# A change to a kernel

A Trainium2 kernel in raw Bass. Each change is traced through the code before it is run; then its result is given, and at the end why.

## The inputs

From the reference program:

~~~python
D_MODEL = 2048
BATCH = 1
SEQ = 1024
DEPTH = 1
DEC_BATCH = 8
DEC_SEQ = 16
PAST_LEN = 2048
CHUNK = 64
D_MIX = D_MODEL
D_GROUP = D_MIX // 4
ATT_HEADS = 8
ATT_DH = D_GROUP // ATT_HEADS
BAND = 8
REL_CLIP = 128
ML_HEADS = 4
ML_DH = D_GROUP // ML_HEADS
CONV_W = 3
S5_GROUP_CH = 16
S5_GROUPS = D_GROUP // S5_GROUP_CH
S5_STATE = 64
NORM_EPS = 1e-6
SPLITS = (D_GROUP,) * 4 + (D_GROUP,) * 5 + (2 * ML_HEADS,) + (D_GROUP,) * 4 + (D_GROUP,) * 2
D_IN = 15 * D_GROUP + 2 * ML_HEADS
kernel_name = "hybrid_streaming_encoder_step"
~~~

The reference program's inputs, by name, type and shape:

~~~text
x_prompt: float32 [1, 1024, 2048]
x_sample: float32 [8, 16, 2048]
cache_attn_k: float32 [1, 8, 512, 8, 64]
cache_attn_v: float32 [1, 8, 512, 8, 64]
state_mlstm_C: float32 [1, 8, 4, 128, 128]
state_mlstm_n: float32 [1, 8, 4, 128]
state_mlstm_m: float32 [1, 8, 4]
state_conv: float32 [1, 8, 2, 512]
state_s5_re: float32 [1, 8, 32, 64]
state_s5_im: float32 [1, 8, 32, 64]
norm_g: float32 [1, 2048]
w_in: float32 [1, 2048, 7688]
w_out: float32 [1, 2048, 2048]
attn_rel_bias: float32 [1, 8, 257]
mlstm_b_if: float32 [1, 8]
conv_w: float32 [1, 3, 512]
s5_A_re: float32 [1, 32, 64]
s5_A_im: float32 [1, 32, 64]
s5_log_dt: float32 [1, 32]
s5_B_re: float32 [1, 32, 64, 16]
s5_B_im: float32 [1, 32, 64, 16]
s5_C_re: float32 [1, 32, 16, 64]
s5_C_im: float32 [1, 32, 16, 64]
s5_D: float32 [1, 512]
s5_w_glu: float32 [1, 512, 512]
s5_b_glu: float32 [1, 512]
final_norm_g: float32 [2048]
~~~

## The kernel

This version passes the check below. Parts that the changes do not touch are left out, as marked.

~~~python
import concourse.bass as bass
from concourse import mybir
from contextlib import ExitStack
D = 2048
NP, NSTR, DT = 1024, 8, 16
NS = NSTR * DT
NT = NP + NS
TT = NT // 128
KT = D // 128
GC = NT // 3
BAND_KEYS = 640
SK = 512 + DT
LC = 8
NCP = NP // LC
NCS = NS // LC
NC = NCP + NCS
# ... lines 17 to 27 left out
NTILES = 60
def encoder_program(nc, x_all, x_t, w_in_t, w_gate, w_out_t, g_in, g_out, bias_p, bias_s, b_if, m_init,
# ... lines 30 to 38 left out
    AX = mybir.AxisListType.X
    ds = bass.ds
    def dram(name, shape):
        return nc.dram_tensor(name, shape, F, kind="Internal").ap()
    uT = dram("u_scratch", [NTILES, 128, NT])
# ... lines 44 to 49 stand in the diff
            return top.enter_context(nc.semaphore(name))
        def sb(stack, name, shape, dt=F):
            return stack.enter_context(nc.sbuf_tensor(name, shape, dt))
# ... lines 53 to 73 left out
        ident = sb(top, "ident", [128, 128])
# ... lines 75 to 81 left out
        PW = sb(top, "PW", [128, 2, LC + 1, 16])
        E1 = sb(top, "E1", [128, 2, 16])
        s5k = sb(top, "s5k", [128, 3, 16])
        G = top.enter_context(nc.psum_tensor("G", [128, 3, 512], F))
        X = top.enter_context(nc.psum_tensor("X", [128, 5, 512], F))
# ... lines 87 to 156 left out
        sk = sb(st3, "sk", [128, 4, NS])
        sv = sb(st3, "sv", [128, 4, NS])
# ... lines 159 to 179 stand in the diff
        WT = sb(st5, "WT", [128, 4, 128])
        wsk = sb(st5, "wsk", [128, 4, 128])
        vn1 = sb(st5, "vn1", [128, 4, 129])
        hn = sb(st5, "hn", [128, 4, 128])
        moz = sb(st5, "moz", [128, 2, 4, 128])
        md = sb(st5, "md", [128, 2, 4])
# ... lines 186 to 191 stand in the diff
        EM = sb(st5m, "EM", [128, 4, 128])
        CT = sb(st5m, "CT", [128, 4, 129])
        yb = sb(st5m, "yb", [128, 4, 128])
        st5m.close()
# ... lines 196 to 204 stand in the diff
        st6 = ExitStack()
        gl = sb(st6, "gl", [128, 4, NT])
# ... lines 207 to 272 left out
        s5_in = sem("s5_in")
# ... lines 274 to 277 left out
        ab_done = sem("ab_done")
        vt5_mm = sem("vt5_mm")
        k5_mm = sem("k5_mm")
# ... lines 281 to 292 stand in the diff
        d_done = sem("d_done")
        vn_mm, kn_mm, st_mm = (sem(n) for n in ("vn_mm", "kn_mm", "st_mm"))
# ... lines 295 to 305 left out
        zero_done = sem("zero_done")
        tq_in, c_in = sem("tq_in"), [sem("c_in0"), sem("c_in1")]
        ct_in, n_in_ct = [sem("ct_in0"), sem("ct_in1")], sem("n_in_ct")
        qm_done, wkm_done = sem("qm_done"), sem("wkm_done")
        tp_done, cu_mm, cn_mm = sem("tp_done"), sem("cu_mm"), sem("cn_mm")
# ... lines 311 to 316 left out
        wsm_done = sem("wsm_done")
# ... lines 318 to 362 left out
            return cv[:, f % 2] if f < 3 else cv[:, 2]
        def conv_read(f):
# ... lines 365 to 370 stand in the diff
            def __call__(self, ins):
                self.count += 1
                ins.then_inc(self.on, 1)
                self.eng.wait_ge(self.on, self.base + self.count)
# ... lines 375 to 404 left out
        def _(sp):
# ... lines 406 to 408 left out
            def store_u(T, j, evacs=None):
                sp.wait_ge(evac_done, evacs or 3 * T + j + 4)
                if isinstance(T, int) and T <= T_SU(3, 0):
                    sp.dma_start(uT[T].rearrange("p (i n) -> p i n", i=LC)[:, :, GC // LC * j:GC // LC * (j + 1)],
                                 ev[:, j].rearrange("p (i n) -> p i n", i=LC)).then_inc(u_stored[j], 16)
                else:
                    sp.dma_start(uT[T, :, GC * j:GC * j + GC], ev[:, j]).then_inc(u_stored[j], 16)
# ... lines 416 to 503 left out
            def attention(i, last):
                sp.wait_ge(ay_stored, 16 * i + 16)
                stored(4 + 4 * i + 3)
                sp.dma_start(az[:, :], uT[7 + 4 * i, :, 0:NP]).then_inc(z_in, 16)
                for g in range(8):
                    gemms(8 + 4 * i, g, 8, 4)
                    if g == 3 and last:
                        for n, dst in ((2, sv), (1, sk)):
                            sp.dma_start(dst[:, :, :], uT[T_ATT(0, n):T_ATT(3, n) + 1:4, :, NP:NT].rearrange("i p n -> p i n")).then_inc(ss_in, 16)
# ... lines 513 to 521 left out
            sp.wait_ge(s5c, S5_PREP)
# ... lines 523 to 531 left out
            for n, dst in ((0, sq), (3, sz)):
                sp.dma_start(dst[:, :, :], uT[T_ATT(0, n):T_ATT(3, n) + 1:4, :, NP:NT].rearrange("i p n -> p i n")).then_inc(ab_in, 16)
            sp.dma_start(sbias[:, :], bias_s).then_inc(ab_in, 16)
            def streams(i, last):
                for s in range(2):
# ... lines 537 to 541 left out
                    sp.dma_start(kv_new[i, s], uT[5 + 4 * i + s, :, 512:NT]).then_inc(kv_out, 16)
# ... lines 543 to 546 left out
            sp.wait_ge(sy_done, 9)
            for i in range(4):
# ... lines 549 to 564 stand in the diff
                             rows[:, :, ds(c * 128, 128)].rearrange("k h n -> (k h) n").unsqueeze(0).broadcast_to([128, 8, 128])).then_inc(mq_in[s], 16)
                for n, heads in enumerate((uT[20:24], uT[24:31:2], uT[25:32:2])):
# ... lines 567 to 594 stand in the diff
                else:
# ... lines 596 to 603 stand in the diff
                for s in range(2):
                    c = 2 * i + s
                    sp.wait_ge(my_done, c + 2)
                    for n in range(2):
                        sp.dma_start(moz[:, n], uT[32 + n:42 + n:3, :, ds(c * 128, 128)].rearrange("h p n -> p h n")).then_inc(mo_in, 16)
# ... lines 609 to 612 left out
                    sp.dma_start(yT[4:8, :, ds(c * 128, 128)].rearrange("h p n -> p h n"), yb[:, :, :]).then_inc(my_stored, 16)
# ... lines 614 to 618 left out
            for n in range(2):
                sp.dma_start(moz[:, n], uT[32 + n:42 + n:3, :, NP:NT].rearrange("h p n -> p h n")).then_inc(tq_in, 16)
# ... lines 621 to 624 left out
            sp.dma_start(cnat[:, 0], c_init[0]).then_inc(c_in[0], 16)
            sp.dma_start(ct8[0][:, :, 0:128], c_init_t[0]).then_inc(ct_in[0], 16)
            sp.dma_start(cnat[:, 1], c_init[1]).then_inc(c_in[1], 16)
            sp.dma_start(ct8[1][:, :, 0:128], c_init_t[1]).then_inc(ct_in[1], 16)
            for h in range(4):
# ... lines 630 to 634 left out
                sp.dma_start(c_stream[h], cnat[:, h % 2]).then_inc(c_out[h % 2], 16)
                if h < 2:
# ... lines 637 to 639 left out
                    sp.dma_start(cnat[:, h], c_init[h + 2]).then_inc(c_in[h], 16)
# ... lines 641 to 645 left out
            sp.dma_start(yT[4:8, :, NP:NT].rearrange("h p n -> p h n"), hn[:, :, :]).then_inc(my_stored, 16)
# ... lines 647 to 802 left out
        def _(pe):
            mm = nc.tensor.matmul
            tr = nc.tensor.transpose
# ... lines 806 to 826 left out
            def spread_rstd(p):
                bank = (None, X[:, 3], X[:, 4], G[:, 1])[p]
# ... lines 829 to 838 left out
            def gate_products(kk, j):
                gs_ = slice(GC * j, GC * j + GC)
                bank = X[0:16, min(j, 1), 0:GC]
# ... lines 842 to 886 left out
            def scores(i, g):
# ... lines 888 to 891 left out
                first = ak[:, 128 * k0:128 * k0 + min(n, 512)]
# ... lines 893 to 901 left out
            def attention(i, last_pair):
# ... lines 903 to 908 left out
                for g in range(8):
# ... lines 910 to 922 left out
                    for h in range(2):
                        for t in range(nk):
                            bk, c0 = pslot(h, t)
# ... lines 926 to 943 left out
            with pe.Fori(0, 4) as i:
                for s in range(2):
# ... lines 946 to 970 left out
                    tr(X[0:DT, 3, 0:128], sS[:, 512:SK], ident[:, :]).then_inc(pt_mm, 1)
# ... lines 972 to 987 left out
                    tr(X[:, 2, 0:128], sO, ident[:, :]).then_inc(so_mm, 1)
# ... lines 989 to 1041 stand in the diff
                waits()
                for h in range(4):
                    last = tr(X[:, 3, 128 * h:128 * h + 128], qkv[2][:, h], ident[:, :])
# ... lines 1045 to 1051 left out
            with pe.Fori(0, 4) as i:
                for s in range(2):
                    c = 2 * i + s
                    def waits():
                        pe.wait_ge(t1_done, 15)
# ... lines 1057 to 1095 left out
            for h in range(4):
# ... lines 1097 to 1103 left out
                for b in (0, 2, 4, 6, 1, 3, 5, 7):
                    pair = slice(32 * (b // 2), 32 * (b // 2) + 32)
# ... lines 1106 to 1118 stand in the diff
            pe.wait_ge(cu_done, 4)
            for h in range(4):
                last = tr(X[:, 1, 128 * h:128 * h + 128], hn[:, h], ident[:, :])
# ... lines 1122 to 1158 left out
        def _(act):
# ... lines 1160 to 1175 left out
            def spread_rstd(p):
                bank = (None, X[:, 3], X[:, 4], G[:, 1])[p]
# ... lines 1178 to 1268 left out
            def attention(i, last_pair):
                for src, dst in ((k_cache, k_shift), (v_cache, v_shift)):
                    act.dma_start(dst[ds(2 * i, 2)].rearrange("b r n -> r b n"),
                                  src[ds(2 * i, 2), DT:512, :].rearrange("b r n -> r b n")).then_inc(outs_done, 16)
                act.wait_ge(tp_mm, 9 * i + 2)
                fn(avn[:, :, :].rearrange("p a n -> p (a n)"), X[:, 3:5, :].rearrange("p a n -> p (a n)"), ACT.Copy).then_inc(tp_evac, 1)
# ... lines 1275 to 1296 left out
            with act.Fori(0, 4) as i:
                for s in range(2):
                    b = 2 * i + s
                    act.wait_ge(vt_mm, b + 1)
                    fn(vnew[:, :], X[0:DT, 4], ACT.Copy).then_inc(vt_ev, 1)
# ... lines 1302 to 1304 left out
                    fn(sPT[:, :], X[:, 2], ACT.Copy).then_inc(pt_ev, 1)
                    fn(sPN[:, :], X[0:DT, 3, 0:128], ACT.Copy).then_inc(pt_ev, 1)
                    scale = (128 ** -0.5, 1.0)[s]
                    evac(24 + 2 * i + s, 1, 0, ACT.Copy, scale)
                    act.wait_ge(so_mm, 2 * b + 4)
                    fn(sO, X[:, 4, 0:128], ACT.Copy).then_inc(pt_ev, 1)
                    evac(24 + 2 * i + s, 1, 1, ACT.Copy, scale)
# ... lines 1312 to 1326 stand in the diff
                    c = 2 * i + s
                    evacs(44 + 2 * i, 3 * s, 6, [COPY, SILU])
                    act.wait_ge(vn_mm, c + 1)
                    fn(vn1[:, :, 0:128], X[:, 3].rearrange("p (h n) -> p h n", h=4), ACT.Copy).then_inc(vn_done, 1)
# ... lines 1331 to 1339 left out
            fn(vn1[:, :, 0:128], X[:, 3].rearrange("p (h n) -> p h n", h=4), ACT.Copy).then_inc(vn_done, 1)
# ... lines 1341 to 1343 left out
            act.wait_ge(wsm_done, 1)
# ... lines 1345 to 1355 left out
            def evac_conv(T, j, after):
                act.wait_ge(bank_full, 3 * T + j + 4)
                act.wait_ge(zero_done, after)
                fn(cv[:, 2, GC * j:GC * j + GC], G[:, j, 0:GC], ACT.Copy).then_inc(evac_done, 1)
            for j in range(3):
                evac_conv(T_CF(3, 0), j, conv_read(2))
            def high_y(t, ps):
                for p in ps:
# ... lines 1364 to 1368 left out
                    fn(ypart(yhi, p), yraw(p), ACT.Copy).then_inc(yhi_done, 1)
# ... lines 1370 to 1415 left out
        def _(dve):
            v = nc.vector
            tt, stt, tsc, cp = v.tensor_tensor, v.scalar_tensor_tensor, v.tensor_scalar, v.tensor_copy
            MUL, ADD, SUB, MAX, MIN = ALU.mult, ALU.add, ALU.subtract, ALU.max, ALU.min
# ... lines 1420 to 1425 left out
            def spread(t):
                rstd(t)
                dve.wait_ge(rstd_done, t + 1)
                tsc(diag[:, t % 3], ident[:, :], stat[:, 3, t:t + 1], None, MUL).then_inc(diag_done, 1)
# ... lines 1430 to 1586 left out
            def add_max(i, g):
# ... lines 1588 to 1600 left out
                v.reduce_max(ast[:, g % 2, 0:2], aS[:, g % 2, :, 0:n], AX, negate=True).then_inc(s_max, 1)
# ... lines 1602 to 1629 left out
            v.memset(qblk[:, :, :], 0.0).then_inc(zero_done, 1)
            dve.wait_ge(zero_done, 1)
            with dve.Fori(0, 4) as i:
                for s in range(2):
                    b = 2 * i + s
                    bs = ds(b * DT, DT)
                    cp(svb[:, :, :], sv[:, :, bs]).then_inc(kq_done, 1)
                    cp(skn[:, :, :], sk[:, :, bs]).then_inc(kq_done, 1)
                    dve.wait_ge(ab_in, 112)
                    cp(qblk[0:64, :, 0:DT], sq[0:64, :, bs]).then_inc(kq_done, 1)
                    cp(qblk[64:128, :, DT:2 * DT], sq[64:128, :, bs]).then_inc(kq_done, 1)
# ... lines 1641 to 1643 left out
                    v.reduce_max(sst[:, 0:1], sS[:, :], AX, negate=True).then_inc(ss_max, 1)
# ... lines 1645 to 1647 left out
                    tsc(sS[:, :], sS[:, :], sst[:, 2:3], None, MUL).then_inc(ss_p, 1)
                    dve.wait_ge(so_mm, 2 * b + 5)
# ... lines 1650 to 1677 stand in the diff
                m = 1
# ... lines 1679 to 1725 stand in the diff
                for V, e in ((Va, Ex[0]), (Vb, Ex[1])):
                    c5(tt(V[:, :, 0:3], X5[:, :, :, 0:NCP], e[:, :, 0:3], MUL))
                    c5(tt(V[:, 0, 3], X[:, 2, 0:NCP], e[:, 0, 3], MUL))
                    for half in range(2):
                        n = slice(64 * half, 64 * half + 64)
                        c5(tt(V[:, 1, 3, n], X[:, half, 3 * NC:3 * NC + 64], e[:, 1, 3, n], MUL))
                c5(tt(Va[:, 0], Va[:, 0], Vb[:, 1], SUB))
                c5(tt(Va[:, 1], Va[:, 1], Vb[:, 0], ADD))
                for n in range(2):
# ... lines 1735 to 1741 stand in the diff
                c5(tt(Va, Vb, Ex[1], MUL))
                c5(tt(after[:, 0], after[:, 0], Va[:, 1], ADD))
                c5(tt(after[:, 1], after[:, 1], Va[:, 0], SUB))
# ... lines 1745 to 1747 left out
                for step in range(2):
# ... lines 1749 to 1755 left out
                    c5(tt(dst[:, 1, 3], SX[:, 0, 1, 3], X[:, 1, 3 * NC + 64 + step:3 * NC + 80:2], ADD))
                    last = tt(dst[:, :, 0:3], SX[:, 0, :, 0:3], X5[:, :, :, NCP + step:NC:2], ADD)
                    if step == 0:
# ... lines 1759 to 1765 stand in the diff
            def ml_gates(c, s, mask):
                for h in range(4):
                    last = stt(EM[:, h], bc[:, s, 0, h], col[:, ds(c, 1), 2, h], mask[:, :], ADD, ADD)
# ... lines 1769 to 1777 left out
            def ml_norm(c, d2, h_out):
# ... lines 1779 to 1787 left out
                tt(h_out.rearrange("p (a h) n -> p a h n", a=2), P[:, :, :, 0:128],
                   inv.unsqueeze(3).broadcast_to([128, 2, 2, 128]), MUL).then_inc(hn_done, 1)
# ... lines 1790 to 1815 left out
            k = Chain(dve, zero_done, 4)
            k(v.memset(qm[:, :], 0.0))
# ... lines 1818 to 1834 stand in the diff
                dve.wait_ge(c_in[s], 16 * (h // 2) + 16)
                tt(cnat[:, s], cnat[:, s], dec[:, h, 8:16].unsqueeze(2).broadcast_to([128, NSTR, 128]), MUL).then_inc(cdec, 1)
# ... lines 1837 to 1845 stand in the diff
            dve.wait_ge(tp_done, 4)
            ml_norm(8, md, hn[:, :, :])
# ... lines 1848 to 1851 left out
            def glu(f):
# ... lines 1853 to 1858 left out
                tt(zn, zn, gsg[:, :].rearrange("p (i n) -> p n i", i=LC), MUL).then_inc(gy_done, 1)
# ... lines 1860 to 1873 left out
            def low_y(t, ps):
                for p in ps:
                    dve.wait_ge(yhi_done, 4 * t + p + 1)
                    tt(ypart(ylo, p), yraw(p), ypart(yhi, p).bitcast(F), SUB).then_inc(ylo_done, 1)
            def low_w(t, c, kh):
                for p in range(4 * kh, 4 * kh + 4):
                    dve.wait_ge(ohi_done, 32 * t + 8 * c + p + 1)
                    sl = (slice(None), slice(2 * (p % 4), 2 * (p % 4) + 2))
                    tt(olo[kh][sl], orw[:, p % 4], ohi[kh][sl].bitcast(F), SUB).then_inc(olo_done, 1)
# ... lines 1883 to 1887 left out
            def last_tile_first_columns(a):
                dve.wait_ge(oq_done, 31 + a)
                v.reduce_sum(fst[:, a, 4:5], fst[:, a, 0:3], AX).then_inc(ms_done, 1)
# ... lines 1891 to 1910 left out
            for t in range(3):
                for c in range(4):
# ... lines 1913 to 1917 left out
                    for a in range(3):
                        dve.wait_ge(ob_mm, 12 * t + 3 * c + a + 2)
                        cs = slice(512 * c, 512 * c + 512)
                        tt(xo[:, a, cs], outbank(c, a), xo[:, a, cs], ADD).then_inc(xa_done, 1)
                        if c == 3 and t == 2:
                            last_tile_norm(a)
                        elif c == 3:
                            n = 3 * t + a
                            dve.wait_ge(oq_done, 12 * t + 10 + a)
                            v.reduce_sum(fst[:, a, 4:5], fst[:, a, 0:4], AX).then_inc(ms_done, 1)
# ... lines 1928 to 1942 left out
S5_CUTS = ((0, 8, 10, 18, 18), (0, 4, 6, 15, 18), (0, 4, 6, 15, 18), (0, 4, 6, 15, 18))
LOW_BEHIND = 2
# ... lines 1945 to 1952 stand in the diff
         ("conv_p", (4, 128, 2)), ("conv_s", (4, 128, NSTR, 2)), ("s5_last", (128, 2, 16, 9))]
def kernel(**inputs):
    import numpy as np
# ... lines 1956 to 1964 left out
    for names, tile in ((("su",), T_SU), (("aq", "ak", "av", "az"), T_ATT), (("mq",), T_MQ), (("mk", "mv"), T_KV),
                        (("mo", "mz", "sz"), T_S5), (("cc", "cz"), T_CE), (("cx", "cb"), T_CF)):
        for kind, n in enumerate(names):
            for i in range(4):
                c0 = start[n] + 128 * i
# ... lines 1970 to 1975 left out
    bias_p = np.where(hidden[None], np.float32(NEG), rb[:, idx]).astype(np.float32)
    q, j = np.arange(DT)[:, None], np.arange(SK)[None, :]
# ... lines 1978 to 1993 stand in the diff
        "bias_p": bias_p, "bias_s": bias_s,
        "b_if": a["mlstm_b_if"][0].reshape(2, 4).T, "m_init": a["state_mlstm_m"][0].T,
        "k_cache": a["cache_attn_k"][0].reshape(NSTR, 512, 512),
        "k_cache_t": a["cache_attn_k"][0].reshape(NSTR, 512, 4, 128).transpose(0, 3, 2, 1), "v_cache": a["cache_attn_v"][0].reshape(NSTR, 512, 512),
        "c_init": a["state_mlstm_C"][0].transpose(1, 2, 0, 3), "c_init_t": a["state_mlstm_C"][0].transpose(1, 3, 0, 2), "n_init": a["state_mlstm_n"][0].transpose(2, 1, 0),
        "conv_w": a["conv_w"][0].reshape(3, 4, 128).transpose(2, 0, 1),
# ... lines 2000 to 2007 stand in the diff
    }
    nc = bacc.Bacc("TRN2", target_bir_lowering=False, num_devices=1, dynamic_dma_scratch_size=256)
    arrays = {k: np.ascontiguousarray(v) for k, v in arrays.items()}
# ... lines 2011 to 2028 left out
~~~

## The check

Each version is built for the chip and then run in the instruction-level simulator with its race detector on. The run must end, and the outputs must be finite and agree with the reference within bounds. A version can fail by a data race, a semaphore race, a deadlock, NaN or inf, wrong values, a read of memory that it has not written, or a refusal by the build. The simulator fills memory that was never written with NaN and refuses most reads of bytes that still belong to an earlier tile. The race detector takes semaphore waits and drains, with what follows from them, as order. Queue order serves between TensorE's matmuls and transposes, except in the row-tile case below; on another engine it does not order a compute instruction's write after an earlier compute instruction's read, whatever the distance. It also counts as data races, when nothing orders them, two engines on one PSUM bank and 32-partition quadrant, reads included; two matmuls from different row tiles of one tiling mode into one bank and quadrant; and two Pool instructions in which different Q7 cores both read or both write the same 16 partitions, the cores being counted from each operand's start partition. A wait on an engine's compute instruction covers its earlier compute instructions. Most reads of SBUF or PSUM bytes last written under another tensor's name are refused, padding included.

## Change 1, to the kernel above

~~~diff
--- before.py
+++ after.py
@@ -44,6 +44,7 @@
     yT = dram("y_scratch", [KT, 128, NT])
     rows = dram("gate_rows", [2, 4, NT])
     gS5 = dram("s5_gelu", [4, 128, LC * NC])
+    kd = dram("s5_kernels", [8, 16, 15 * 16])
     top = ExitStack()
     with top:
         def sem(name):
@@ -159,21 +160,24 @@
         sO = sS[:, 0:128]
         st3.close()
         st4 = ExitStack()
-        u4 = [sb(st4, f"u4{st}", [128, LC, NC]) for st in (0, 1, 3)]
-        AC = sb(st4, "AC", [128, 2, 4, LC, 32])
-        VT = sb(st4, "VT", [128, 2, LC, 128])
-        T1 = VT[:, :, :, :].rearrange("p r t n -> p (r t n)")[:, 0:NT]
-        Kt = sb(st4, "Kt", [128, 2, 4, 32])
+        Bb = sb(st4, "Bb", [128, 2, 4, 32])
+        Kpad = sb(st4, "Kpad", [128, 2, 15 * 16])
+        u8 = sb(st4, "u8", [128, 8, NC])
+        Wc = sb(st4, "Wc", [128, 2, 4, LC + 1, 16])
+        Vt = sb(st4, "Vt", [128, 2, 4, LC, 16])
+        VT = sb(st4, "VT", [128, 2, 4, 128])
+        Tz = sb(st4, "Tz", [128, 8, 128])
+        T1 = sb(st4, "T1", [128, 8, NC])
         E5 = sb(st4, "E5", [128, 2, 4, NCP + 1])
         XS = sb(st4, "XS", [128, 2, 4, NC])
-        u4.insert(2, XS[:, :, :, :].rearrange("p r s n -> p (r s) n"))
-        wq = sb(st4, "wq", [128, 2, 4, 32])
-        BC = sb(st4, "BC", [128, 2, 2, 4, 32])
+        BC = sb(st4, "BC", [128, 2, 2, 4, 16])
+        w5 = sb(st4, "w5", [128, 4 * (LC + 1) * 16])
         s0 = sb(st4, "s0", [128, 2, 4, 8])
-        wqf = wq[:, :, :, :].rearrange("p t s c -> p (t s c)")
-        dD = wqf[0:32, 0:128]
-        SX = wqf[:, 0:128].rearrange("p (o r s n) -> p o r s n", o=2, r=2, s=4)
-        FO = wqf[:, 128:200].rearrange("p (r s n) -> p r s n", r=2, s=4)
+        dD = sb(st4, "dD", [128, 2, 16])
+        SX = sb(st4, "SX", [128, 2, 2, 4, 8])
+        FO = sb(st4, "FO", [128, 2, 4, 9])
+        Va = Vt[:, :, :, :, :].rearrange("p r s t c -> p r s (t c)")
+        Vb = VT[:, :, :, :]
         st4.close()
         st5 = ExitStack()
         q2 = sb(st5, "q2", [128, 4, 128])
@@ -186,6 +190,7 @@
         nin = sb(st5, "nin", [128, 4, NSTR])
         nout = sb(st5, "nout", [128, 4, NSTR])
         wsm = sb(st5, "wsm", [128, 4, NSTR])
+        wsp = sb(st5, "wsp", [128, 4, 2])
         st5m = ExitStack()
         mqkv = sb(st5m, "mqkv", [128, 2, 3, 4, 128])
         bc = sb(st5m, "bc", [128, 2, 2, 4, 128])
@@ -196,9 +201,9 @@
         st5f = ExitStack()
         ct8 = [sb(st5f, "ct80", [128, NSTR, 129])]
         qm = sb(st5f, "qm", [128, NSTR * (128 + DT)])
-        wkm = sb(st5f, "wkm", [128, NSTR, 128])
+        wkm = sb(st5f, "wkm", [128, 2, 128])
         cnat = sb(st5f, "cnat", [128, 2, NSTR, 128])
-        sb(st5f, "place_of_CT", [128, 1404])
+        sb(st5f, "place_of_CT", [128, 2172])
         ct8.append(sb(st5f, "ct81", [128, NSTR, 129]))
         st5f.close()
         st5.close()
@@ -281,12 +286,11 @@
         vt5_ev = sem("vt5_ev")
         k5_ev = sem("k5_ev")
         x5_mm = sem("x5_mm")
-        u4_in = [sem(f"u4_in{st}") for st in range(4)]
+        u8_in, kd_out, tz_in = sem("u8_in"), sem("kd_out"), sem("tz_in")
         ca_done = sem("ca_done")
         xs_done = sem("xs_done")
         y5_mm = sem("y5_mm")
         t1_done = sem("t1_done")
-        toep_mm = sem("toep_mm")
         g5_stored = sem("g5_stored")
         mq_in = [sem("mq_in0"), sem("mq_in1")]
         mo_in = sem("mo_in")
@@ -365,6 +369,18 @@
             return 6 + 12 * f + 5
         def outbank(c, a):
             return X[:, a] if c % 2 == 0 else G[:, a]
+        def pair_bank(r):
+            return (X[:, 0, 0:256], X[:, 1, 0:256], X[:, 4, 256:512])[r]
+        def head_rows(a):
+            return slice(64 * a, 64 * a + 64)
+        def input_places(ri, st):
+            if st < 3:
+                return ((ri, NC * st, slice(0, NC)),)
+            if ri == 0:
+                return ((2, 0, slice(0, NC)),)
+            return ((0, 3 * NC, slice(0, 64)), (1, 3 * NC, slice(64, NC)))
+        def output_place(st, a):
+            return X[:, 3 + a, NC * st:NC * st + NC] if st < 3 else X[:, 1 + a, 0:NC]
         class Chain:
             def __init__(self, eng, on, base=0):
                 self.eng, self.on, self.base, self.count = eng, on, base, 0
@@ -549,16 +565,29 @@
                 sp.dma_start(yT[i, :, NP:NT], sz[:, i]).then_inc(ay_stored, 16)
             sp.wait_ge(ay_stored, 144)
             sp.wait_ge(so_mm, 19)
-            def load_u4(f, st):
-                for g in range(4):
-                    sp.dma_start(u4[st][32 * g:32 * g + 32, g:LC, :],
-                                 uT[f, 32 * st:32 * st + 32].rearrange("p (i n) -> p i n", i=LC)[:, 0:LC - g, :]).then_inc(u4_in[st], 16)
+            def load_u8(f):
+                for t in range(LC):
+                    sp.dma_start(u8[16 * t:16 * t + 16, :, :],
+                                 uT[f].rearrange("(h c) (i n) -> i c h n", h=8, i=LC)[LC - 1 - t]).then_inc(u8_in, 16)
+            def load_toeplitz(f):
+                sp.wait_ge(k5_ev, f + 1)
+                for st in range(4):
+                    sp.dma_start(kd[2 * st:2 * st + 2].rearrange("a c n -> c a n"),
+                                 Kpad[32 * st:32 * st + 16, :, :]).then_inc(kd_out, 16)
+                sp.wait_ge(kd_out, 64 * f + 64)
+                for t in range(LC):
+                    sp.dma_start(Tz[16 * t:16 * t + 16, :, :],
+                                 kd.rearrange("h c n -> c h n")[:, :, 16 * t:16 * t + 128]).then_inc(tz_in, 16)
+            def store_gelu(f):
+                for t in range(LC):
+                    sp.dma_start(gS5[f].rearrange("(h c) (i n) -> i c h n", h=8, i=LC)[t],
+                                 T1[16 * t:16 * t + 16, :, :]).then_inc(g5_stored, 16)
             def load_bc(f):
                 sp.dma_start(BC[:, 0], s5_b[:, :, ds(4 * f, 4), :]).then_inc(bc_in, 16)
                 sp.dma_start(BC[:, 1], s5_c[:, :, ds(4 * f, 4), :]).then_inc(bc_in, 16)
             def load_s0(f):
                 sp.dma_start(s0[:, :, :, :], s5_s0[:, :, ds(4 * f, 4), :]).then_inc(s5_in, 16)
-                sp.dma_start(dD, s5_d[:, ds(4 * f, 4), :].rearrange("c s n -> c (s n)")).then_inc(s5_in, 16)
+                sp.dma_start(dD[:, :, :], s5_d[:, f]).then_inc(s5_in, 16)
             def load_chunk(c, s):
                 sp.wait_ge(my_done, c + 1)
                 sp.dma_start(bc[:, s].rearrange("p k h n -> p (k h) n"),
@@ -567,28 +596,26 @@
                     sp.dma_start(mqkv[:, s, n], heads[:, :, ds(c * 128, 128)].rearrange("h p n -> p h n")).then_inc(mq_in[s], 16)
             def s5(f, last):
                 sp.wait_ge(t1_done, 3 * f + 3)
-                load_u4(f, 2)
+                load_u8(f)
                 gemms(32 + 3 * f, 0, S5_CUTS[f], 3)
                 gemms(32 + 3 * f, 1, S5_CUTS[f], 3)
+                load_toeplitz(f)
                 for n, (t, kh, j) in enumerate(gemm_segs(2, S5_CUTS[f], 3)):
                     if n == 2 and not last:
-                        sp.wait_ge(ca_done, f + 2)
+                        sp.wait_ge(ab_done, f + 1)
                         load_bc(f + 1)
-                        sp.wait_ge(toep_mm, f + 1)
-                        for st in (0, 1, 3):
-                            load_u4(f + 1, st)
                     gemm(32 + 3 * f + t, kh, j)
                 sp.wait_ge(xs_done, f + 2)
-                sp.dma_start(s5_last[:, :, ds(4 * f, 4), :], FO).then_inc(g5_stored, 16)
+                sp.dma_start(s5_last[:, :, ds(4 * f, 4), :], FO[:, :, :, :]).then_inc(g5_stored, 16)
                 if not last:
                     load_s0(f + 1)
                 sp.wait_ge(t1_done, 3 * f + 6)
-                sp.dma_start(gS5[f], T1).then_inc(g5_stored, 16)
+                store_gelu(f)
                 if last:
                     first, *others = gemm_segs(3, S5_CUTS[f], 3)
                     gemm(32 + 3 * f + first[0], first[1], first[2])
-                    sp.wait_ge(g5_stored, 144)
-                    sp.wait_ge(y5_mm, 12)
+                    sp.wait_ge(g5_stored, 592)
+                    sp.wait_ge(y5_mm, 8)
                     load_chunk(0, 0)
                     for t, kh, j in others:
                         gemm(32 + 3 * f + t, kh, j)
@@ -596,8 +623,6 @@
                     gemms(32 + 3 * f, 3, S5_CUTS[f], 3)
             load_bc(0)
             load_s0(0)
-            for st in (0, 1, 3):
-                load_u4(0, st)
             for f in range(4):
                 s5(f, f == 3)
             def mlstm(i):
@@ -989,53 +1014,40 @@
             for f in range(4):
                 gemms(32 + 3 * f, 0, S5_CUTS[f], 3)
                 pe.wait_ge(sy_done, 9)
+                pe.wait_ge(t1_done, 3 * f + 3)
+                pe.wait_ge(ca_done, f + 2)
+                for ri in range(2):
+                    for st in range(4):
+                        for a in range(2):
+                            last = mm(X[32 * st:32 * st + 32, 3 + a, 0:128], Bb[head_rows(a), ri, st],
+                                      Wc[head_rows(a), ri, st, 0:LC].rearrange("p j c -> p (j c)"), start=(ri == 0), stop=(ri == 1))
+                last.then_inc(k5_mm, 1)
                 pe.wait_ge(ab_done, f + 1)
-                pe.wait_ge(t1_done, 3 * f + 3)
                 for ri in range(2):
-                    for hf in range(2):
-                        for st in range(4):
-                            last = tr(X[:, 2 * ri + hf, 128 * st:128 * st + 128],
-                                      AC[:, ri, st, 4 - 4 * hf:8 - 4 * hf].rearrange("p t c -> p (t c)"), ident[:, :])
-                        last.then_inc(vt5_mm, 1)
-                for st in range(4):
-                    for t in range(LC):
-                        o = X[32 * (t % 4):32 * (t % 4) + 32, 4, 128 * (t // 4) + 32 * st:128 * (t // 4) + 32 * st + 32]
-                        mm(o, AC[:, 0, st, t], BC[:, 1, 0, st], start=True, stop=False)
-                        last = mm(o, AC[:, 1, st, t], BC[:, 1, 1, st], start=False, stop=True)
-                last.then_inc(k5_mm, 1)
+                    for st in range(4):
+                        last = tr(X[:, ri, 128 * st:128 * st + 128], Vt[:, ri, st].rearrange("p t c -> p (t c)"), ident[:, :])
+                    last.then_inc(vt5_mm, 1)
                 gemms(32 + 3 * f, 1, S5_CUTS[f], 3)
-                pe.wait_ge(vt5_ev, 4 * f + 4)
-                pe.wait_ge(k5_ev, f + 1)
-                for st in range(4):
-                    pe.wait_ge(u4_in[st], 64 * f + 64)
-                    for ri in range(2 if st < 3 else 1):
-                        for hf in range(2):
-                            mm(X[:, ri, NC * st:NC * st + NC] if st < 3 else X[:, 2, 0:NC], VT[:, ri, 4 * hf + st], u4[st][:, 3 + 4 * hf, :],
-                               start=(hf == 0), stop=(hf == 1))
-                for half in range(2):
-                    n = slice(64 * half, 64 + 80 * half)
-                    for hf in range(2):
-                        mm(X[:, half, 3 * NC:3 * NC + n.stop - n.start], VT[:, 1, 4 * hf + 3], u4[3][:, 3 + 4 * hf, n],
-                           start=(hf == 0), stop=(hf == 1))
-                for bk, c0, i0, i1 in Y5_BANKS:
-                    for hf in range(2):
-                        a = max(i0, 4 * hf)
-                        if a < i1:
-                            for st in range(4):
-                                last = mm(X[32 * st:32 * st + 32, bk, c0 + NC * (a - i0):c0 + NC * (i1 - i0)], Kt[:, hf, st],
-                                          u4[st][:, a - 4 * hf:i1 - 4 * hf, :].rearrange("p a n -> p (a n)"), start=(hf == 0), stop=False)
-                    if bk == 2:
-                        last.then_inc(x5_mm, 1)
-                last.then_inc(toep_mm, 1)
+                pe.wait_ge(vt5_ev, 2 * f + 2)
+                pe.wait_ge(u8_in, 128 * f + 128)
+                for ri in range(2):
+                    for st in range(4):
+                        for bank, c0, n in input_places(ri, st):
+                            for a in range(2):
+                                last = mm(X[head_rows(a), bank, c0:c0 + n.stop - n.start], VT[:, ri, st, head_rows(a)],
+                                          u8[:, 2 * st + a, n], start=True, stop=True)
+                last.then_inc(x5_mm, 1)
                 gemms(32 + 3 * f, 2, S5_CUTS[f], 3)
-                pe.wait_ge(ca_done, f + 2)
                 pe.wait_ge(xs_done, f + 2)
-                for bk, c0, i0, i1 in Y5_BANKS:
-                    for i in range(i0, i1):
+                pe.wait_ge(tz_in, 128 * f + 128)
+                for group in ((0, 1, 2), (3,)):
+                    for st in group:
+                        for a in range(2):
+                            mm(output_place(st, a), Tz[:, 2 * st + a], u8[:, 2 * st + a], start=True, stop=False)
                         for ri in range(2):
-                            for st in range(4):
-                                last = mm(X[32 * st:32 * st + 32, bk, c0 + NC * (i - i0):c0 + NC * (i - i0) + NC],
-                                          AC[:, ri, st, i], XS[:, ri, st, :], start=False, stop=(i == i1 - 1 and ri == 1))
+                            for a in range(2):
+                                last = mm(output_place(st, a), Wc[head_rows(a), ri, st, 1:LC + 1].rearrange("p j c -> p (j c)"),
+                                          XS[head_rows(a), ri, st], start=False, stop=(ri == 1))
                     last.then_inc(y5_mm, 1)
                 gemms(32 + 3 * f, 3, S5_CUTS[f], 3)
             def ml_front(qkv, waits):
@@ -1106,13 +1118,15 @@
                     mm(o[pair], qm[:, 128 * b + 32 * (b // 2):128 * b + 32 * (b // 2) + 32], ct8[h % 2][:, b], start=(b % 2 == 0), stop=False)
                 mm(o, WT[:, h], vn1[:, h], start=False, stop=True).then_inc(tp_done, 1)
                 pe.wait_ge(wkm_done, h + 1)
-                for hf in range(2):
-                    last = mm(X[:, hf], vn1[:, h, 0:128],
-                              wkm[:, 4 * hf:4 * hf + 4].rearrange("p b k -> p (b k)"), start=True, stop=True)
-                last.then_inc(cu_mm, 1)
                 if h:
                     pe.wait_ge(n_done, h)
                 mm(X[:, 4, 0:NSTR], wsk[:, h], wsm[:, h], start=True, stop=True).then_inc(cn_mm, 1)
+                for r in range(4):
+                    two = slice(32 * r, 32 * r + 32)
+                    places = ((X[:, 2, 258:386], 0, 1), (X[:, 3, 258:386], 1, 2)) if r == 3 else ((pair_bank(r), 0, 2),)
+                    for place, e0, e1 in places:
+                        last = mm(place, vn1[two, h, 0:128], wkm[two, e0:e1].rearrange("p e k -> p (e k)"), start=True, stop=True)
+                last.then_inc(cu_mm, 1)
                 pieces(HEAD_AT + 3 * h + 1, HEAD_AT + 3 * h + 3)
             pieces(TURN_AT, TURN_AT + 1)
             pe.wait_ge(hn_done, 10)
@@ -1312,15 +1326,17 @@
                     evac(24 + 2 * i + s, 1, 2, ACT.Copy, scale)
             for f in range(4):
                 evacs(32 + 3 * f, 0, S5_CUTS[f], [SIGM, SILU, SILU])
-                for e in range(4):
-                    act.wait_ge(vt5_mm, 4 * f + e + 1)
-                    fn(VT[:, e // 2, 4 * (e % 2):4 * (e % 2) + 4].rearrange("p a n -> p (a n)"), X[:, e],
-                       ACT.Copy).then_inc(vt5_ev, 1)
+                for ri in range(2):
+                    act.wait_ge(vt5_mm, 2 * f + ri + 1)
+                    fn(VT[:, ri].rearrange("p s n -> p (s n)"), X[:, ri], ACT.Copy).then_inc(vt5_ev, 1)
                 evacs(32 + 3 * f, 1, S5_CUTS[f], [SIGM, SILU, SILU])
                 evacs(32 + 3 * f, 2, S5_CUTS[f], [SIGM, SILU, SILU])
-                for bk, c0, i0, i1 in Y5_BANKS:
-                    act.wait_ge(y5_mm, 3 * f + bk - 1)
-                    fn(T1[:, NC * i0:NC * i1], X[:, bk, c0:c0 + NC * (i1 - i0)], ACT.Gelu_apprx_tanh).then_inc(t1_done, 1)
+                by_head = T1[:, :, :].rearrange("p (s a) n -> p s a n", a=2)
+                act.wait_ge(y5_mm, 2 * f + 1)
+                for a in range(2):
+                    fn(by_head[:, 0:3, a], X[:, 3 + a, 0:3 * NC].rearrange("p (s n) -> p s n", s=3), ACT.Gelu_apprx_tanh).then_inc(t1_done, 1)
+                act.wait_ge(y5_mm, 2 * f + 2)
+                fn(by_head[:, 3], X[:, 1:3, 0:NC], ACT.Gelu_apprx_tanh).then_inc(t1_done, 1)
                 evacs(32 + 3 * f, 3, S5_CUTS[f], [SIGM, SILU, SILU])
             with act.Fori(0, 4) as i:
                 for s in range(2):
@@ -1650,28 +1666,23 @@
                     o = X[:, 2, 0:128].rearrange("p (h n) -> p h n", h=4)
                     tt(sz[0:64, :, bs], o[0:64, :, 0:DT], sz[0:64, :, bs], MUL)
                     tt(sz[64:128, :, bs], o[64:128, :, DT:2 * DT], sz[64:128, :, bs], MUL).then_inc(sy_done, 1)
-            for st in (0, 1, 3):
-                for g in range(1, 4):
-                    last = v.memset(u4[st][32 * g:32 * g + 32, 0:g, :], 0.0)
-            last.then_inc(zero_done, 1)
+            v.memset(Bb[:, :, :, :], 0.0)
+            v.memset(Kpad[:, :, :], 0.0).then_inc(zero_done, 1)
             dve.wait_ge(zero_done, 2)
-            Va = VT[:, 0].rearrange("p (a b) n -> p a b n", a=2)
-            Vb = VT[:, 1].rearrange("p (a b) n -> p a b n", a=2)
-            We = VT[:, 1, 4:8].rearrange("p (r a) (b n) -> p r (a b) n", r=2, b=2)
             with dve.Fori(0, 4) as f:
                 c5 = Chain(dve, s5c, S5_PREP + f * S5_STEPS)
                 st4s = ds(4 * f, 4)
                 dve.wait_ge(bc_in, 32 * f + 32)
                 c5(tsc(BC[:, 1, 1], BC[:, 1, 1], -1.0, None, MUL))
-                Bb = [VT[:, 1, 1 + n].rearrange("p (s c) -> p s c", s=4) for n in range(2)]
-                w = VT[:, 1, 3].rearrange("p (s c) -> p s c", s=4)
-                co_re, co_im = (s5k[:, n, st4s].unsqueeze(2).broadcast_to([128, 4, 32]) for n in (1, 2))
-                c5(tt(Bb[0], BC[:, 0, 0], co_re, MUL))
+                w = w5[:, 0:64].rearrange("p (s c) -> p s c", s=4)
+                Bs = [Bb[:, n, :, 0:16] for n in range(2)]
+                co_re, co_im = (s5k[:, n, st4s].unsqueeze(2).broadcast_to([128, 4, 16]) for n in (1, 2))
+                c5(tt(Bs[0], BC[:, 0, 0], co_re, MUL))
                 c5(tt(w, BC[:, 0, 1], co_im, MUL))
-                c5(tt(Bb[0], Bb[0], w, SUB))
-                c5(tt(Bb[1], BC[:, 0, 1], co_re, MUL))
+                c5(tt(Bs[0], Bs[0], w, SUB))
+                c5(tt(Bs[1], BC[:, 0, 1], co_re, MUL))
                 c5(tt(w, BC[:, 0, 0], co_im, MUL))
-                c5(tt(Bb[1], Bb[1], w, ADD))
+                c5(tt(Bs[1], Bs[1], w, ADD))
                 c5(v.memset(E5[:, 0, :, 0:1], 1.0))
                 c5(v.memset(E5[:, 1, :, 0:1], 0.0))
                 c5(cp(E5[:, :, :, 1], E1[:, :, st4s]))
@@ -1679,47 +1690,34 @@
                 while m < NCP:
                     a, b = slice(1, m + 1), slice(m + 1, 2 * m + 1)
                     mul = [E5[:, n:n + 1, :, m:m + 1].broadcast_to([128, 2, 4, m]) for n in range(2)]
-                    w = We[:, :, :, 0:m]
+                    w = w5[:, 0:512].rearrange("p (r s n) -> p r s n", r=2, s=4)[:, :, :, 0:m]
                     c5(tt(E5[:, :, :, b], E5[:, :, :, a], mul[0], MUL))
                     c5(tt(w, E5[:, :, :, a], mul[1], MUL))
                     c5(tt(E5[:, 0, :, b], E5[:, 0, :, b], w[:, 1], SUB))
                     c5(tt(E5[:, 1, :, b], E5[:, 1, :, b], w[:, 0], ADD))
                     m *= 2
                 dve.wait_ge(t1_done, 3 * f + 3)
-                dve.wait_ge(g5_stored, 32 * f + 16)
-                for g in range(1, 4):
-                    v.memset(u4[2][32 * g:32 * g + 32, 0:g, :], 0.0)
-                ACv = [AC[:, n].rearrange("p s t c -> p t s c") for n in range(2)]
-                full = [128, LC, 4, 32]
-                pw = [[PW[:, n, o:o + LC, st4s].unsqueeze(3).broadcast_to(full) for n in range(2)] for o in range(2)]
-                Bx = [x.unsqueeze(1).broadcast_to(full) for x in Bb]
-                w = VT[:, 0].rearrange("p t (s c) -> p t s c", s=4)
-                c5(tt(ACv[0], pw[0][0], Bx[0], MUL))
-                c5(tt(w, pw[0][1], Bx[1], MUL))
-                c5(tt(ACv[0], ACv[0], w, SUB))
-                c5(tt(ACv[1], pw[0][0], Bx[1], MUL))
-                c5(tt(w, pw[0][1], Bx[0], MUL))
-                tt(ACv[1], ACv[1], w, ADD).then_inc(ab_done, 1)
+                dve.wait_ge(g5_stored, 144 * f + 16)
+                def powers(out, count, x, more, less):
+                    full = [128, count, 4, 16]
+                    by_power = [out[:, n].rearrange("p s t c -> p t s c") for n in range(2)]
+                    pw = [PW[:, n, 0:count, st4s].unsqueeze(3).broadcast_to(full) for n in range(2)]
+                    xs = [y.unsqueeze(1).broadcast_to(full) for y in x]
+                    w = w5[:, 0:64 * count].rearrange("p (s t c) -> p t s c", s=4, t=count)
+                    c5(tt(by_power[0], pw[0], xs[0], MUL))
+                    c5(tt(w, pw[1], xs[1], MUL))
+                    c5(tt(by_power[0], by_power[0], w, more))
+                    c5(tt(by_power[1], pw[0], xs[1], MUL))
+                    c5(tt(w, pw[1], xs[0], MUL))
+                    return tt(by_power[1], by_power[1], w, less)
+                powers(Wc, LC + 1, [BC[:, 1, n] for n in range(2)], ADD, SUB).then_inc(ca_done, 1)
+                dve.wait_ge(ca_done, f + 2)
+                powers(Vt, LC, Bs, SUB, ADD).then_inc(ab_done, 1)
+                dve.wait_ge(s5_in, 32 * f + 48)
+                dve.wait_ge(k5_mm, f + 1)
+                cp(Kpad[:, :, 8 * 16:15 * 16], X[:, 3:5, 16:128])
+                tt(Kpad[:, :, 7 * 16:8 * 16], X[:, 3:5, 0:16], dD[:, :, :], ADD).then_inc(k5_ev, 1)
                 dve.wait_ge(ab_done, f + 1)
-                dve.wait_ge(k5_mm, f + 1)
-                c5(cp(Kt[:, :, :, :].rearrange("p h s c -> p (h s c)"), X[:, 4, 0:256]))
-                dve.wait_ge(s5_in, 32 * f + 48)
-                tt(Kt[0:32, 0].rearrange("p s c -> p (s c)"), X[0:32, 4, 0:128], dD, ADD).then_inc(k5_ev, 1)
-                dve.wait_ge(k5_ev, f + 1)
-                Cx = [BC[:, 1, n] for n in range(2)]
-                def add_product(out, m, op):
-                    for t in range(0, LC, 2):
-                        im = PW[:, 1, 1 + t:3 + t, st4s].unsqueeze(3).broadcast_to([128, 2, 4, 32])
-                        c5(tt(wq[:, :, :, :], im, Cx[m].unsqueeze(1).broadcast_to([128, 2, 4, 32]), MUL))
-                        last = tt(out[:, t:t + 2], out[:, t:t + 2], wq[:, :, :, :], op)
-                        if t < LC - 2:
-                            c5(last)
-                    return last
-                c5(tt(ACv[0], pw[1][0], Cx[0].unsqueeze(1).broadcast_to(full), MUL))
-                c5(tt(ACv[1], pw[1][0], Cx[1].unsqueeze(1).broadcast_to(full), MUL))
-                c5(add_product(ACv[0], 1, ADD))
-                add_product(ACv[1], 0, SUB).then_inc(ca_done, 1)
-                dve.wait_ge(ca_done, f + 2)
                 dve.wait_ge(x5_mm, f + 1)
                 X5 = X[:, 0:2, 0:3 * NC].rearrange("p r (s n) -> p r s n", s=3)
                 Ex = [E5[:, n:n + 1, :, 0:NCP].broadcast_to([128, 2, 4, NCP]) for n in range(2)]
@@ -1735,7 +1733,6 @@
                     for st in range(4):
                         r8 = s5k[:, 0, ds(4 * f + st, 1)]
                         c5(v.tensor_tensor_scan(Vb[:, n, st], r8.broadcast_to([128, NCP]), Va[:, n, st], 0.0, MUL, ADD))
-                dve.wait_ge(toep_mm, f + 1)
                 after = XS[:, :, :, 1:NCP + 1]
                 c5(v.memset(XS[:, :, :, 0:1], 0.0))
                 c5(tt(after, Vb, Ex[0], MUL))
@@ -1759,7 +1756,7 @@
                         c5(last)
                 last.then_inc(xs_done, 1)
                 assert c5.count == S5_STEPS, c5.count
-            dve.wait_ge(g5_stored, 144)
+            dve.wait_ge(g5_stored, 592)
             for z in (v.memset(CT[:, :, :], 0.0), v.memset(vn1[:, :, 128:129], 1.0)):
                 z.then_inc(zero_done, 1)
             dve.wait_ge(zero_done, 4)
@@ -1818,17 +1815,19 @@
             tt(wsm[:, :, :], col[:, 8, 1].unsqueeze(2).broadcast_to([128, 4, NSTR]),
                bmask[:, :].unsqueeze(1).broadcast_to([128, 4, NSTR]), MUL).then_inc(wsm_done, 1)
             dve.wait_ge(wsm_done, 1)
+            v.reduce_sum(wsp[:, :, :], wsm[:, :, :].rearrange("p h (r e) -> p h e r", e=2), AX).then_inc(wsm_done, 1)
+            dve.wait_ge(wsm_done, 2)
             dve.wait_ge(q2_done, 9)
             dve.wait_ge(wk_done, 9)
             def spread_head(h):
                 if h:
-                    dve.wait_ge(cn_mm, h)
+                    dve.wait_ge(cu_mm, h)
                     dve.wait_ge(tp_done, h)
                 cp(ct8[h % 2][:, :, 128], nin[:, h]).then_inc(n_in_ct, 1)
                 cp(qm[:, :].rearrange("p (b n) -> p b n", b=NSTR)[:, :, 0:DT],
                    q2[:, h].rearrange("p (b n) -> p b n", b=NSTR)).then_inc(qm_done, 1)
-                tt(wkm[:, :, :], wsk[:, h:h + 1].broadcast_to([128, NSTR, 128]),
-                   wsm[:, h].unsqueeze(2).broadcast_to([128, NSTR, 128]), MUL).then_inc(wkm_done, 1)
+                tt(wkm[:, :, :], wsk[:, h:h + 1].broadcast_to([128, 2, 128]),
+                   wsp[:, h].unsqueeze(2).broadcast_to([128, 2, 128]), MUL).then_inc(wkm_done, 1)
             for h in range(4):
                 s = h % 2
                 spread_head(h)
@@ -1837,9 +1836,10 @@
                 tt(nout[:, h], nin[:, h], dec[:, h, 8:16], MUL).then_inc(cdec, 1)
                 dve.wait_ge(cdec, 2 * h + 2)
                 dve.wait_ge(cu_mm, h + 1)
-                for hf in range(2):
-                    cs = cnat[:, s, 4 * hf:4 * hf + 4].rearrange("p b k -> p (b k)")
-                    last = tt(cs, cs, X[:, hf], ADD)
+                first, third = (cnat[:, s, b:b + n].rearrange("p b k -> p (b k)") for b, n in ((0, 4), (4, 2)))
+                tt(first.rearrange("p (a n) -> p a n", a=2), first.rearrange("p (a n) -> p a n", a=2), X[:, 0:2, 0:256], ADD)
+                tt(third, third, pair_bank(2), ADD)
+                last = tt(cnat[:, s, 6:8], cnat[:, s, 6:8], X[:, 2:4, 258:386], ADD)
                 last.then_inc(cu_done, 1)
                 dve.wait_ge(cn_mm, h + 1)
                 tt(nout[:, h], nout[:, h], X[:, 4, 0:NSTR], ADD).then_inc(n_done, 1)
@@ -1945,8 +1945,7 @@
 TILE1_BEHIND, WEIGHTS_AT, SPREAD_AT = 9, (4, 9), (16, 12, 8)
 SQUARE_AT = ((12,), (6, 9, 12), (4, 9, 12))
 LAST_COLUMNS = (slice(0, 768), slice(768, 2048))
-S5_PREP, S5_STEPS = 56, 99
-Y5_BANKS = ((2, 144, 0, 2), (3, 0, 2, 5), (4, 0, 5, 8))
+S5_PREP, S5_STEPS = 56, 86
 _OUTS = [("y_all", (NT, D)), ("kv_new", (4, 2, 128, 640)), ("k_shift", (NSTR, 512 - DT, 512)),
          ("v_shift", (NSTR, 512 - DT, 512)), ("c_prompt", (4, 128, 128)), ("n_prompt", (128, 4)),
          ("m_last", (4, 16)), ("c_stream", (4, 128, NSTR, 128)), ("n_stream", (128, 4, NSTR)),
@@ -1978,16 +1977,14 @@
     bias_s = rb[:, np.clip(q + 512 - j, -128, 128) + 128].reshape(128, SK)
     def states(x):
         return x.reshape((16, 2, 64) + x.shape[2:]).transpose((1, 2, 0) + tuple(range(3, x.ndim + 1))).reshape((128, 16) + x.shape[2:])
-    def spread(x):
-        x = x.reshape(16, 2, 64, 16)
-        out = np.zeros((2, 64, 16, 32), np.float32)
-        out[0, :, :, 0:16] = x[:, 0].transpose(1, 0, 2)
-        out[1, :, :, 16:32] = x[:, 1].transpose(1, 0, 2)
-        return out.reshape(128, 16, 32)
+    def heads(x):
+        return x.reshape(16, 2, 64, 16).transpose(1, 2, 0, 3).reshape(128, 16, 16)
     def spread_d(x):
-        out = np.zeros((32, 16, 32), np.float32)
-        out[np.arange(32), :, np.arange(32)] = x.reshape(16, 32).T
-        return out
+        out = np.zeros((4, 32, 4, 2, 16), np.float32)
+        d = x.reshape(4, 4, 2, 16)
+        for c in range(16):
+            out[:, c, :, :, c] = d[:, :, :, c].transpose(1, 0, 2)
+        return out.reshape(128, 4, 2, 16)
     arrays = {
         "x_all": x_all, "x_t": x_all.reshape(3, GC, KT, 128).transpose(0, 3, 2, 1), "w_in_t": w_in_t, "w_gate": w_gate, "w_out_t": w_out_t,
         "g_in": a["norm_g"][0].reshape(KT, 128).T, "g_out": np.broadcast_to(a["final_norm_g"], (128, D)),
@@ -2000,8 +1997,8 @@
         "conv_buf": a["state_conv"][0].reshape(NSTR, 2, 4, 128).transpose(2, 3, 0, 1),
         "s5_par": np.stack([states(a["s5_A_re"][0]), states(a["s5_A_im"][0]),
                             states(np.broadcast_to(a["s5_log_dt"][0][:, None], (32, 64)))], axis=1),
-        "s5_b": np.stack([spread(a["s5_B_re"][0]), spread(a["s5_B_im"][0])], axis=1),
-        "s5_c": np.stack([spread(a["s5_C_re"][0].transpose(0, 2, 1)), spread(a["s5_C_im"][0].transpose(0, 2, 1))], axis=1),
+        "s5_b": np.stack([heads(a["s5_B_re"][0]), heads(a["s5_B_im"][0])], axis=1),
+        "s5_c": np.stack([heads(a["s5_C_re"][0].transpose(0, 2, 1)), heads(a["s5_C_im"][0].transpose(0, 2, 1))], axis=1),
         "s5_s0": np.stack([states(a["state_s5_re"][0].transpose(1, 2, 0)), states(a["state_s5_im"][0].transpose(1, 2, 0))], axis=1),
         "s5_d": spread_d(a["s5_D"][0]),
         "w_glu": a["s5_w_glu"][0].reshape(4, 128, 512).transpose(1, 0, 2), "b_glu": a["s5_b_glu"][0].reshape(4, 128).T,
~~~

### Trace

1. Hunks in order.
 - New DRAM `kd`.
 - The st4 layout is redone: Bb, Kpad, u8, Wc, Vt, VT, Tz, T1, E5, XS, BC, w5, s0, dD, SX, FO.
 - `wsp` is added; `wkm` shrinks to 2x128; `place_of_CT` grows.
 - Semaphores `u8_in`, `kd_out`, `tz_in` replace `u4_in` and `toep_mm`.
 - Helpers `pair_bank`, `head_rows`, `input_places`, `output_place` appear.
 - SP gets `load_u8`, `load_toeplitz`, `store_gelu`; `g5_stored` goes to 592, `y5_mm` to 8.
 - PE gets new k5, transpose, x5 and y5 matmuls on X banks 0-4, and row-tiled cu matmuls.
 - ACT: VT and gelu evacuations.
 - DVE: `powers`, Kpad, `wsp`, cnat adds. S5_STEPS becomes 86. Host layouts change.

2. Space. Old st4: 13824+8192+8192+1024+4128+4608+1024+2048+256 = 43296 B. New: Bb 1024, Kpad to 2944, u8 to 7552, Wc to 12160, Vt to 16256, VT to 20352, Tz to 24448, T1 to 29056, E5 to 33184, XS to 37792, BC to 38816, w5 to 41120, and the four small ones end at 42304. It shrinks. `wsp` adds 32 B to st5; growth is small. In st5f, wkm loses 768 elements and the placeholder gains 768, so ct81 keeps its relative place.

3. Does the Chain count match? 1+6+3 = 10; seven doublings of 4 give 38; two `powers` calls of 5 give 48. The old code had 38+5+1+2+8+7 = 61 before the shared rest, and 99-61 = 38. 48+38 = 86, equal to S5_STEPS.

4. Is the algebra right? Partition block t of u8 holds time 7-t, and VT row (t,c) holds A^t B: the state input is right. Tz reads `16 * t` plus 16j, block t+j; Kpad block 7 is K_0, so the lag is t+j-7 = j-i. `X[:, 3:5, 16:128]` is lags 1-7, 112 columns, matching 8*16:15*16. Wc[0] = re*Cre + im*(-Cim), and Wc[1] = re*(-Cim) - im*Cre; ADD and SUB give the right signs. y5 uses Wc powers 1 to 8. `spread_d` puts d at partition 32*st+c, diagonal c, matching the k5 output rows. `heads` gives 128x16x16, stacked to 128x2x16x16 for BC.

5. PSUM, k5. Row tile a writes bank 3+a only, and each st its own quadrant; ri=0 starts, ri=1 accumulates. Two row tiles never meet in a bank and quadrant. PE waited `t1_done` 3f+3, so ACT's reads of banks 3, 4, 1, 2 are done.

6. PSUM, x5. K is 128, and head a writes partitions 64a to 64a+63. Places: bank 0 or 1 at 144*st, bank 2 at 0, then 64 and 80 columns at 432 (ends 496 and 512). `start=True` clears only bits and every group is a single matmul, so no sum is lost. Banks 0 and 1 held transposes; `vt5_ev` 2f+2 covers ACT's reads.

7. PSUM, y5. For st=0,1,2 both banks 3 and 4 get a full-K start, then two 64-row accumulations, finished before the next st starts in that bank. st=3 uses banks 1 and 2 after `xs_done`, so DVE's reads are over. Are banks 3 and 4 free of DVE's Kpad read? `tz_in` follows SP's wait on `k5_ev`; yes. Half-row tile 0 stays in banks 3 and 1, tile 64 in 4 and 2. ACT reads banks 3,4 after 2f+1 while PE writes 1,2: different banks.

8. Counts. `g5_stored` gains 16+128 = 144 a pass: base 16, then 160, 304, 448, 592. DVE waits 144f+16; the end waits 592. `t1_done` gains 3 a pass, ending at 15, which mlstm waits for. `y5_mm` 2 a pass, 8 at the end. `u8_in` and `tz_in` 128, `kd_out` 64, `s5_in` 32 over base 16: all match, and every DMA wait is on the full total issued so far.

9. Reuse between passes. Wc and Vt of f+1 are written after `t1_done` 3f+6, hence after y5 and x5. Bb is written earlier, but DVE had waited `k5_mm` f+1. BC is reloaded after `ab_done` f+1, which covers DVE's reads. Kpad: kd_out -> Tz load -> `tz_in` -> y5 -> `t1_done` orders the next write, and the same chain orders kd. u8 waits `t1_done`. dD and s0 reload after `xs_done`. T1: the next gelu follows `xs_done` f+3, which follows DVE's `g5_stored` wait. XS no longer doubles as an input buffer, so dropping `toep_mm` exposes nothing. Va and Vb are written after `x5_mm`.

10. Same-engine DVE writes. The last op of each `powers` is unchained, but `ca_done` is waited before w5 is rewritten, and `ab_done` before Va is. The two Kpad writes are disjoint; the next pass reaches them through `k5_ev`.

11. Deadlock? SP waits `k5_ev` after sending the weights of part 1. DVE needs BC, s0, dD and `k5_mm`, and PE needs part 0 and `ca_done`: all already issued. Then x5 needs u8 and `vt5_ev`; ACT evacuates VT before part 1. No cycle.

12. mLSTM cu. Row tiles 0,1,2 write banks 0,1,4; tile 3 writes banks 2 and 3 at 258:386: each tile has its own banks. Partitions 32r to 32r+31 hold streams 2r and 2r+1, and `wsp` keeps e of the pair, so the places match cnat b 0:4, 4:6, 6:8. The start in banks 2,3 clears bits of groups already stopped; their data stays for `ml_norm`. Could PE's next head write banks 2 or 3 while DVE reads there? The next `qm_done` comes after those adds in DVE's order; the PE wait on it lies in lines left out, but o needs qm. Bank 4 is held by `n_done`. wkm's rewrite now waits `cu_mm` h, the later increment. `wsp` is waited through `wsm_done` 2 before its read.

13. New overlap: cnat slot 0 now begins 2440 elements into st5f, over mqkv slot 1. That slot's last user is chunk 7, before the stream work. The waits ahead of the `c_init` load are left out; ct8[0], loaded beside it, already lies over mqkv slot 0, which is in use later.

14. The DVE memsets of Bb and Kpad cover bytes 0-2944 of st4 with no wait before them. The old ones covered 0-1728, 4608-6336 and 9216-10944 on partitions 32 and up. What st3 keeps at 1728-2944 is left out, so a race with the sz store cannot be shown. Later first writes follow `bc_in` 32, which SP issues after `ay_stored` 144 and `so_mm` 19.

15. Weighing: counts, algebra, bank ownership and reuse chains all close. The riskiest new access is DVE's read of `X[:, 2:4, 258:386]` beside PE's next head, closed by `qm_done` standing after it in DVE order. What remains is unseen overlays (steps 13 and 14). A pass is the expectation.

Verdict before the run: it passes the check (chance of passing: 77 in 100).

### Result

The version passed the check. It also gave the right result on a Trainium2 chip.

## Why change 1 passed

A near version read memory that it had not written, or went out of bounds:

~~~text
RuntimeError: Attempt to read data for sbuf tensor CT (id: 104) accessed memory that's potentially conflicting with
  - ct81 (line 53, 
~~~

From that version to this one:

~~~diff
--- before.py
+++ after.py
@@ -204,5 +204,5 @@
         wkm = sb(st5f, "wkm", [128, 2, 128])
         cnat = sb(st5f, "cnat", [128, 2, NSTR, 128])
-        sb(st5f, "place_of_CT", [128, 1404])
+        sb(st5f, "place_of_CT", [128, 2172])
         ct8.append(sb(st5f, "ct81", [128, NSTR, 129]))
         st5f.close()
~~~

The easiest break is the hand-made overlay of `st5f` on `st5m`. In `st5m`, `mqkv` takes 3072 elements, `bc` 2048 and `EM` 512, so `CT` spans 5632 to 6148 and `yb` follows it. In `st5f`, `ct80` is 1032, `qm` 1152 and `cnat` 2048. Change 1 cuts `wkm` from 1024 to 256 elements.

With `place_of_CT` at 2172, the sizes ahead of `ct81` add up to 1032+1152+256+2048+2172 = 6660, as before the change, and `ct81` starts past `yb`. The near version kept 1404: `ct81` then starts inside `CT` and covers its last elements and all of `yb`. Its message names that pair: a read of `CT` that conflicts with `ct81`. The deciding rule is in the check's text and the message: most reads of bytes last written under another tensor's name are refused.

Which read of `CT` met it is not printed. Likely it is one that closes the prompt part, after the load of `c_init_t[1]` into `ct8[1]`. The collision is one of real bytes, so a chip could lose `CT` data too; the near version on a chip is not run.

The new PSUM use holds as well: row tiles keep separate banks, and `pe.wait_ge(wkm_done, h + 1)` puts each head's update matmuls behind DVE's adds of the head before. The next head's products into `o` are issued ahead of that wait; their order after DVE's reads of banks 2 and 3 rests on a wait in lines left out.

The trace in hindsight. The forecast was right. Step 2 decided it: "wkm loses 768 elements and the placeholder gains 768", so `ct81` stays past `yb`. It did not name `CT` or `yb` as what the padding protects, and step 15 called another access the riskiest. Recounted: 43296 and 42304 bytes, 86 chain steps, 592 on `g5_stored`, 8 on `y5_mm`.

Step 12 leaned on a left-out wait for `qm_done`. The printed `wkm_done` wait orders the update matmuls, but it stands after the next head's products into `o`, so for those the left-out wait is still needed. Steps 13 and 14 left overlays open: `cnat` from 2440 over `mqkv`, and the memsets over `st3` bytes. The pass settles both for the checker; the one right chip result does not prove their order.

To carry over. When a tensor in a hand-overlaid stack shrinks, add up the start of each later tensor in both stacks and check that padding still keeps late-loaded tensors off those the earlier phase has yet to read.
